# Two-layer block with adaptive normalization: gated softmax attention, then mLSTM

A Trainium2 kernel in raw Bass, and a series of changes to it. Each change is traced through the code, then its result is given.

The kernel runs an attention layer and then an mLSTM layer over a stream of 256 tokens by 2048 features kept in SBUF. The sync engine loads weight granules into the five slots of `raw`; the scalar engine copies each into `w_hi`, the vector engine subtracts to get `w_lo`, and the tensor engine forms the products with these weights in three passes from the high and low halves of weights and activations. The semaphores `raw_in`, `hi_ready`, `lo_ready` and `granule_used` pass each slot from one engine to the next. The activations `h_hi` and `h_lo` come from the normalized, turned and modulated input `xn`, through views of one shared buffer `work`. GpSimd computes small powers and spreads `a_row` over all partitions through a DRAM scratch tensor.

## The inputs

The reference program's inputs, by name, type and shape:

~~~text
x: float32 [1, 256, 2048]
c: float32 [1, 2048]
norm_w: float32 [2, 2048]
ada_w: float32 [2, 2048, 6144]
ada_b: float32 [2, 6144]
att_w_in: float32 [1, 2048, 8192]
att_q_norm: float32 [1, 128]
att_k_norm: float32 [1, 128]
att_w_out: float32 [1, 2048, 2048]
mlstm_w_in: float32 [1, 2048, 16400]
mlstm_gate_b: float32 [1, 16]
mlstm_conv_w: float32 [1, 4, 4096]
mlstm_norm_w: float32 [1, 4096]
mlstm_w_out: float32 [1, 4096, 2048]
~~~

## The kernel

This version passes the check below. Parts that the changes do not touch are left out, as marked.

~~~python
from contextlib import ExitStack
import concourse.bass as bass
from concourse import mybir
ALU = mybir.AluOpType
ACT = mybir.ActivationFunctionType
AX = mybir.AxisListType
F32 = mybir.dt.float32
F32R = mybir.dt.float32r
BF16 = mybir.dt.bfloat16
P = 128
D = 2048
SEQ = 256
NT = SEQ // P
KT = D // P
EPS = 1e-6
H0, HD = 16, 128
G0 = 4
HG = H0 // G0
H1, DK, DV = 8, 256, 512
QK1 = H1 * DK
VW1 = H1 * DV
TAPS = 4
SCALE0 = float(HD) ** -0.5
SCALE1 = float(DK) ** -0.5
MASKED = -1e36
NC = 512
KG = 2
UNIT = KT // KG
BODY = 5 * UNIT
HEAD = 4 * UNIT
LEAD = 5
ADA_SLOTS = 4
ADA_START = 8
CHUNKS = D // NC
Q_, K_, V_, Z_, O_ = range(5)
def unit0(u, g, places):
    return [(u, g, r) for r in places]
BLOCKS0 = [
# ... lines 39 to 43 left out
    + [(Q_, 0, 5), (K_, 0, 5), (V_, 0, 4), (V_, 0, 5)],
    unit0(Q_, 0, (6, 7)) + unit0(K_, 0, (6, 7)) + unit0(V_, 0, (6, 7)) + unit0(Z_, 0, (6, 7))
    + unit0(Z_, 1, range(4, 8)) + unit0(Z_, 2, (6, 7)) + unit0(V_, 1, (6, 7)),
]
START = sum(len(b) for b in BLOCKS0)
GROUP0 = [0, START, START + 3 * UNIT, START + 7 * UNIT]
LAST0 = GROUP0[G0 - 1] + BODY
def order0():
    out = [g for b in BLOCKS0 for g in b]
    for g in range(1, G0):
        out += [(u, g, r) for u in ((Q_, K_), (Q_, K_, V_), (Q_, K_, V_, Z_))[g - 1] for r in range(UNIT)]
        out += [(O_, g - 1, r) for r in range(UNIT)]
    return out + [(O_, G0 - 1, r) for r in range(UNIT)]
ORDER0 = order0()
NG0 = len(ORDER0)
IN0 = 12
def in_parts(u, g):
    return (u == Z_ and g < G0 - 1) or (u == V_ and g == 1)
GATE_STEP, F_ROW = 24, 64
GATE_M = F_ROW + H1
GATE_W = GATE_STEP * (KT - 1) + GATE_M
C_ID, C_TRI, C_MASK, C_COS, C_SIN = 0, P, 3 * P, 4 * P, 4 * P + NT * HD
C_ALL = 4 * P + 2 * NT * HD
def build(nc, x, c, norm_w, ada_w, ada_b, att_w_in, att_q_norm, att_k_norm, att_w_out,
          mlstm_w_in, mlstm_gate_b, mlstm_conv_w, mlstm_norm_w, mlstm_w_out, consts, out):
# ... lines 69 to 77 left out
    with ctx:
        def sb(name, shape, dt=F32):
            return ctx.enter_context(nc.sbuf_tensor(name, shape, dt))
        raw = sb("raw", [P, LEAD, KG * NC])
        w_hi = sb("w_hi", [P, LEAD, KG * NC], F32R)
        w_lo = sb("w_lo", [P, LEAD, KG * NC], F32R)
        h_hi = sb("h_hi", [P, KT, SEQ], F32R)
        h_lo = sb("h_lo", [P, KT, SEQ], F32R)
        with ExitStack() as opening_only:
            ada_more = opening_only.enter_context(nc.sbuf_tensor("ada_more", [P, 2, 2, NC], F32))
        y_hi = sb("y_hi", [P, 4, SEQ], F32R)
        y_lo = sb("y_lo", [P, 4, SEQ], F32R)
        stream = sb("stream", [P, NT, D])
        ada_raw = sb("ada_raw", [P, ADA_SLOTS, 2, NC])
        ada_acc = sb("ada_acc", [P, 2, 2, NC])
        ada_bias = sb("ada_bias", [P, 2, NC])
        gate = sb("gate", [P, D])
        scale_c = sb("scale_c", [P, 2, KT])
        shift_c = sb("shift_c", [P, 2, KT])
        cond = sb("cond", [P, KT])
        const = sb("const", [P, C_COS])
        mask_b = sb("mask_b", [P, P], BF16)
        ident_b = sb("ident_b", [P, P], BF16)
        ones = sb("ones", [P, P])
        neg_half = sb("neg_half", [P, 16])
        eps_c = sb("eps_c", [P, 16])
        per_hd = sb("per_hd", [P, 16])
        per_dv = sb("per_dv", [P, NT])
        norm_c = sb("norm_c", [P, 2 * KT])
        vnorm_c = sb("vnorm_c", [P, VW1 // P])
        conv_c = sb("conv_c", [P, 2 * QK1 // P, TAPS])
        with ExitStack() as layer0_only:
            rope_a, rope_b = (layer0_only.enter_context(nc.sbuf_tensor(n, [P, 2, NT, HD], F32))
# ... lines 111 to 116 left out
        a_dram = nc.dram_tensor("a_scratch", (H1, SEQ), F32, kind="Internal").ap()
        stat = sb("stat", [P, 112])
        with ExitStack() as shared_space:
            work = shared_space.enter_context(nc.sbuf_tensor("work", [P, 9728 + 4 * (SEQ + 3)], F32))
# ... lines 121 to 125 left out
        pT1_lo = sb("pT1_lo", [P, 3 * P], F32R)
        sb("work_rest", [P, 4 * (SEQ + 3)])
        def part(a, n, pat=None, **kw):
            v = work[:, a:a + n]
            return v.rearrange(pat, **kw) if pat else v
        xn = part(0, 4096, "p (t n) -> p t n", t=NT)
        conv_rows = raw[:].rearrange("p l n -> p (l n)")[0:TAPS, 0:2 * QK1]
        qk_norm = part(8192, 256, "p (s d) -> p s d", s=2)
        trig = part(8448, 512, "p (s t d) -> p s t d", s=2, t=NT)
        rows_c = work[0:KT, 8960:9088]
        rows_n = work[0:2 * KT, 9088:9216]
        rows_v = work[0:VW1 // P, 9216:9344]
        h_full = part(4096, 1024, "p (b n) -> p b n", b=2)
        qk_in = part(0, 2048, "p (s t h d) -> p s t h d", s=2, t=NT, h=HG)
        qkT = part(0, 2048, "p (h s t) -> p h s t", h=HG, s=2)
        rot = part(2048, 2048, "p (s t h d) -> p s t h d", s=2, t=NT, h=HG)
        pT0 = part(2048, 1536, "p (h n) -> p h n", h=HG)
        swapped = part(4096, 1024, "p (t h d) -> p t h d", t=NT, h=HG)
        v0 = part(5120, 1024, "p (t n) -> p t n", t=NT)
        p0 = part(7168, 1536, "p (h n) -> p h n", h=HG)
        dump0 = part(7168, 1024, "p (t h d) -> p t h d", t=NT, h=HG)
        y0 = part(8704, 1024, "p (t n) -> p t n", t=NT)
        z_work = part(6144, 1024, "p (t n) -> p t n", t=NT)
        z0 = [z_work, gate[:, 0:NT * NC].rearrange("p (t n) -> p t n", t=NT),
              gate[:, NT * NC:2 * NT * NC].rearrange("p (t n) -> p t n", t=NT), z_work]
        v_pad = part(9728, 1024, "p (t n) -> p t n", t=NT)
        v_of = [v0, v_pad, v0, v0]
        parts = [z0[0], z0[1], z0[2], v_pad]
# ... lines 154 to 200 left out
        both = [ctx.enter_context(nc.psum_tensor(f"proj{a}", [P, NT, NC], F32)) for a in range(2)]
        mixes = [ctx.enter_context(nc.psum_tensor(f"mix{a}", [P, 2, NC], F32)) for a in range(2)]
        proj = [[both[a][:, t, :] for t in range(NT)] for a in range(2)]
        mix = [mixes[i // 2][:, i % 2, :] for i in range(4)]
        def sem(name):
            return ctx.enter_context(nc.semaphore(name))
# ... lines 207 to 252 left out
        raw_in = [ctx.enter_context(nc.semaphore(f"raw_in{i}")) for i in range(LEAD)]
        ada_in = [ctx.enter_context(nc.semaphore(f"ada_in{i}")) for i in range(ADA_START)]
        def wait(eng, sem, value):
            if not isinstance(value, int) or value > 0:
                eng.wait_ge(sem, value)
        def number(it, c):
            return it * BODY + c
        def two_loads(n):
            later = n - NG0 - HEAD
            return NG0 <= n < NG0 + UNIT or 0 <= later < (H1 - 1) * BODY and later % BODY < UNIT
        def fills(it, c):
            if isinstance(it, int):
                it, c = 0, number(it, c)
            same = range(c % LEAD, c + 1, LEAD)
            body = range(NG0 + HEAD, NG0 + HEAD + UNIT)
            return it * (BODY // LEAD + sum(n % LEAD == c % LEAD for n in body)) + sum(1 + two_loads(n) for n in same)
        MOD, GATE = 0, 1
        ADA_LATE = 4 * KT
        ADA_GATE0 = ADA_LATE + 4 * KT
        ADA_GATE1 = ADA_GATE0 + 2 * KT
        SUM_AFTER = {10: 1, 21: 2, 36: 3}
        SUM_MOD1 = {70: 4, 87: 5, 95: 6, 110: 7}
        Z_COPIES = ((0, 3), (1, 6), (2, 9), (3, 13))
        Z_ADDS = ((0, 17, z_copied, 1), (1, 20, z_copied, 2), (2, 27, z_copied, 3), (3, 32, z_copied, 4),
                  (0, 35, z_added, 1), (0, 47, z_added, 5), (1, 51, z_added, 2), (2, 53, z_added, 3),
                  (3, 55, z_added, 4))
        X_AFTER = {3: [0, 1], 4: [2, 3]}
        X_AGAIN = 147
# ... lines 281 to 291 left out
        def ada_at(count, span):
            at = {}
            for a in range(count):
                at.setdefault(a * span // count, []).append(a)
            return at
        AT_GATE1 = [{11 + a: [a] for a in range(KT)}, ada_at(KT, 25)]
        SUM_GATE1 = [(28, 0), (29, 1)]
        def in0(g, u):
            return (0, 3, 5, 8)[g] + u + 1
        def late0(g):
            return 1 if g == 1 else 0
        def pair0(u, g, r):
            if u == O_:
                a = r // 2 + (g == 0)
            elif g == 0 and u < V_:
                a = u
            elif g == 0 and u == V_:
                return mixes[0]
            elif in_parts(u, g):
                if r < 6 and not (g == 1 and u == Z_ and r >= 4) or (u, g) == (Z_, 0):
                    return mixes[1]
                a = (u, g) == (Z_, 2)
            else:
                a = u + (g < 3)
            return both[a % 2]
        def load_raw(sp, it, c, src):
            wait(sp, lo_ready, number(it, c) - LEAD + 1)
            sp.dma_start(raw[:, c % LEAD, :].rearrange("p (t n) -> p t n", t=KG), src
                         ).then_inc(raw_in[c % LEAD], 16)
        def load0(sp, c):
            u, g, r = ORDER0[c]
            if u == O_:
                load_out(sp, w_out0, g, 0, c, r)
            else:
                load_raw(sp, 0, c, w_in0[:, KG * r:KG * r + KG, u * D + g * NC:u * D + (g + 1) * NC])
        def load_in1(sp, h, it, c, i):
            u, t0 = i // UNIT, KG * (i % UNIT)
            if u == 0:
                wait(sp, lo_ready, number(it, c) - LEAD + 1)
                dst = raw[:, c % LEAD, :].rearrange("p (t j n) -> p t j n", t=KG, j=2)
                for j in range(2):
                    sp.dma_start(dst[:, :, j, :], w_in1[:, t0:t0 + KG, bass.ds(h * DK + j * QK1, DK)]
                                 ).then_inc(raw_in[c % LEAD], 16)
            else:
                load_raw(sp, it, c, w_in1[:, t0:t0 + KG, bass.ds(2 * QK1 + (u - 1) * VW1 + h * DV, NC)])
        def load_out(sp, w, g, it, c, q):
            t0 = KG * (q % 2)
            load_raw(sp, it, c, w[:, bass.ds(g * 4 + t0, KG), (q // 2) * NC:(q // 2 + 1) * NC])
        def slot_of(n):
            return n % (ADA_START if n < ADA_LATE else ADA_SLOTS)
        def slot_fills(n):
            if n < ADA_LATE:
                return n // ADA_START + 1
            return ADA_LATE // ADA_START + (n - ADA_LATE) // ADA_SLOTS + 1
        def load_ada(sp, n):
# ... lines 347 to 352 left out
            if n % KT == 0:
                wait(sp, ada_tile, n - KT + 1)
                bias = ada_bias[0:1] if kind == MOD else ada_bias[0:1].rearrange("p s n -> p (s n)")
                sp.dma_start(bias, ada_rows[layer:layer + 1, cols[0], cols[1]]).then_inc(ada_bias_in, 16)
            wait(sp, ada_tile, n + 1 - (ADA_START if n < ADA_LATE + ADA_SLOTS else ADA_SLOTS))
            dst = ada_slot[slot_of(n)]
            if kind == GATE:
# ... lines 360 to 369 left out
        def sp_program(sp):
# ... lines 371 to 382 left out
            for i in range(-LEAD, NG0 - LEAD):
# ... lines 384 to 386 left out
                if i == 20:
                    sp.dma_start(trig, consts[:, C_COS:C_ALL].rearrange("p (s t d) -> p s t d", s=2, t=NT)
                                 ).then_inc(norms_in, 16)
                    for j, w in enumerate((att_q_norm, att_k_norm)):
                        sp.dma_start(qk_norm[:, j, :], w[0:1, :].to_broadcast([P, HD])).then_inc(norms_in, 16)
                if i == START:
                    for j, row in enumerate((0, F_ROW)):
# ... lines 394 to 410 left out
            sp_group1(sp, H1 - 2)
            base = NG0 + HEAD + (H1 - 1) * BODY
            for q in range(UNIT):
                load_out(sp, w_out1, H1 - 1, 0, base + q, q)
            for q in range(CHUNKS):
                sp.wait_ge(out_evac, 2 + CHUNKS * (G0 + H1 - 1) + q + 1)
                sp.dma_start(out_v[:, :, q * NC:(q + 1) * NC], stream[:, :, q * NC:(q + 1) * NC]
                             ).then_inc(stored, 16)
            sp.wait_ge(stored, 16 * CHUNKS)
        def hi(act, it, c):
            act.wait_ge(raw_in[c % LEAD], fills(it, c) * 16)
            wait(act, granule_used, number(it, c) - LEAD + 1)
            act.activation(w_hi[:, c % LEAD, :], raw[:, c % LEAD, :], ACT.Copy).then_inc(hi_ready, 1)
        def squares(act, layer, q):
            if layer == 0:
                act.wait_ge(x_in, 16 * CHUNKS)
            else:
                act.wait_ge(x1_chunk, q + 1)
            for t in range(1 if layer and q == CHUNKS - 1 else NT):
                act.activation(xn[:, t, q * NC:(q + 1) * NC], stream[:, t, q * NC:(q + 1) * NC],
                               ACT.Square, scale=float(D) ** -0.5, accum_out=xsq[:, t, q:q + 1]
                               ).then_inc(xsq_ready, 1)
        def norm_act(act, layer):
            act.wait_ge(xrs_step, layer + 1)
            for q in range(CHUNKS):
# ... lines 436 to 438 left out
                act.activation(xn[:, 0, q * NC:(q + 1) * NC], stream[:, 0, q * NC:(q + 1) * NC],
                               ACT.Copy, scale=xrs[:, 0:1]).then_inc(xn_act, 1)
        def turn_bank(layer, q):
            return mix[q % 4] if layer or q < 4 else proj[q // 2 % 2][q % 2]
        def xnT_evac(act, q):
            act.wait_ge(ht_done, q + 1)
            act.activation(xnT[:, 2 * q:2 * q + 2, :].rearrange("p k s -> p (k s)"), turn_bank(0, q)[:], ACT.Copy
                           ).then_inc(xnT_act, 1)
        def by_both(layer, q):
            return q % 2 == 1 if layer else q == 0
        def h_make(act, layer, q):
            act.wait_ge(mod_out, q // 2 + 1 if layer == 0 else 2 * CHUNKS)
            if layer:
                act.wait_ge(ht_done, UNIT + q + 1)
            else:
                act.wait_ge(xnT_act, q + 1)
            wait(act, h_ready, UNIT * layer + q - 1)
            for k in range(2):
                kt = 2 * q + k
                src = turn_bank(layer, q)[:, k * SEQ:(k + 1) * SEQ] if layer else xnT[:, kt, :]
                op = act.activation(h_hi[:, kt, :], src, ACT.Identity, scale=scale_c[:, layer, kt:kt + 1],
                                    bias=shift_c[:, layer, kt:kt + 1])
                if by_both(layer, q):
                    op.then_inc(h_act, 1)
                    continue
                act.activation(h_full[:, q % 2, k * SEQ:(k + 1) * SEQ], src, ACT.Identity,
                               scale=scale_c[:, layer, kt:kt + 1],
                               bias=shift_c[:, layer, kt:kt + 1]).then_inc(h_act, 1)
        def z_copy(act, j, c):
            act.wait_ge(granule_used, c + 1)
            act.activation(parts[j], mixes[1][:], ACT.Copy).then_inc(z_copied, 1)
        def z_silu(act):
            for g in range(G0 - 1):
                act.wait_ge(z_added, 6 + g)
                act.activation(z0[g], z0[g], ACT.Silu).then_inc(z_ready, 1)
        def q_evac(act, g, c):
            wait(act, s0_done, g)
            qk_evac(act, g, 0, c)
        def qk_evac(act, g, u, c):
            act.wait_ge(granule_used, c + 1)
            ps = pair0(u, g, UNIT - 1)
            act.activation(qk_in[:, u].rearrange("p t h d -> p t (h d)"), ps[:], ACT.Copy)
            wait(act, in_evac, in0(g, u) - 1)
            for t in range(NT):
                for h in range(HG):
# ... lines 484 to 486 left out
            op.then_inc(in_evac, 1)
        def vz_evac(act, g, u, c, dst, func=ACT.Copy):
            act.wait_ge(granule_used, c + 1)
            act.activation(dst, pair0(u, g, UNIT - 1)[:], func).then_inc(in_evac, 1)
        def copy_evac(act, u, end, dst, func=ACT.Copy):
            act.wait_ge(granule_used, end)
            act.activation(dst, both[u % 2][:], func).then_inc(in_evac, 1)
        def qkT_evac(act, g):
            act.wait_ge(qkt_done, g + 1)
            for i in range(2):
                op = act.activation(qkT[:, 2 * i:2 * i + 2].rearrange("p h s t -> p h (s t)"), mixes[i][:], ACT.Copy)
            op.then_inc(qkT_ready, 1)
# ... lines 499 to 507 left out
        def pT0_evac(act, g):
            act.wait_ge(pt0_done, g + 1)
            for i in range(2):
                op = act.activation(pT0[:, 2 * i:2 * i + 2, :], mixes[i][:, :, 0:3 * P], ACT.Copy)
            op.then_inc(pT0_ready, 1)
# ... lines 513 to 521 left out
        def gate_evac(act, bank, b):
            act.wait_ge(gate_summed, b + 1)
            act.activation(gate[:, (b % CHUNKS) * NC:(b % CHUNKS + 1) * NC], mix[bank][:], ACT.Copy
                           ).then_inc(gate_out, 1)
        def qk_copy(act, h, end):
            act.wait_ge(granule_used, end)
            act.activation(qk_tok, both[0][:], ACT.Copy).then_inc(in_evac, 1)
        def conv_in(act, h):
            act.wait_ge(qk_turned, h + 1)
            act.activation(qk_pad[:, :, TAPS - 1:], mixes[1][:].rearrange("p b (j t) -> p (b j) t", j=2), ACT.Copy
                           ).then_inc(qk_padded, 1)
        def silu_qk(act, h):
            act.wait_ge(conv_step, 16 * h + 16)
            act.activation(cv.rearrange("p j t -> p (j t)"), cv.rearrange("p j t -> p (j t)"), ACT.Silu
                           ).then_inc(qk1_ready, 1)
# ... lines 537 to 545 left out
        def pT1_evac(act, h):
            act.wait_ge(pt1_done, h + 1)
            act.activation(pT1_hi[:], mix[1][:, 0:3 * P], ACT.Copy).then_inc(pT1_hi_ready, 1)
        def v1_evac(act, h, end):
            act.wait_ge(granule_used, end)
            act.activation(v1_hi[:], both[1][:], ACT.Copy).then_inc(v1_hi_ready, 1)
        def squares1(act, h):
            act.wait_ge(pv1_done, h + 1)
            for t in range(NT):
                op = act.activation(y1[:, t, :], mix[2 + t][:], ACT.Square, accum_out=ss1[:, t:t + 1])
            op.then_inc(sq1_ready, 1)
        def act_group1(act, h, it, base):
            def end(u):
                return number(it, base + UNIT * (u + 1))
            return {7: [lambda: qk_copy(act, h, end(0))],
                    8: [lambda: conv_in(act, h)],
                    13: [lambda: silu_qk(act, h)],
                    14: [lambda: decay1(act, h)],
                    15: [lambda: v1_evac(act, h, end(1))],
                    18: [lambda: pT1_evac(act, h)],
                    20: [lambda: squares1(act, h)],
                    23: [lambda: copy_evac(act, 2, end(2), o1, ACT.Sigmoid)],
                    31: [lambda: copy_evac(act, 3, end(3), z1, ACT.Silu)]}
        def run(eng, prepare, it, base, n, tasks, start=0, first={}):
            for i in range(start, n):
                for task in first.get(i, []):
                    task()
                prepare(eng, it, base + i + LEAD)
                for task in tasks.get(i, []):
                    task()
        def merged(*tables):
            out = {}
            for t in tables:
                for i, tasks in t.items():
                    out.setdefault(i, []).extend(tasks)
            return out
        def gate_tasks(fn, places, b0):
            return {p: [lambda j=j, bank=bank: fn(bank, b0 + j)] for j, (p, bank) in enumerate(places)}
        def act_program(act):
            act.wait_ge(consts_in, 16)
            act.activation(mask_b[:], const[:, C_MASK:C_MASK + P], ACT.Copy)
            act.activation(ident_b[:], ident, ACT.Copy).then_inc(masks_ready, 1)
            act.wait_ge(rows_turned, 1)
            act.activation(cond[:], proj[1][0][:, 0:KT], ACT.Silu).then_inc(cond_ready, 1)
            for q in range(CHUNKS):
                squares(act, 0, q)
# ... lines 592 to 594 left out
            layer0 = merged(
# ... lines 596 to 610 left out
                 GROUP0[3] + 34: [lambda: y_hi_act(act, 3, None, y_hi_last)]},
                {LAST0 + 2 * q + 3: [lambda q=q: squares(act, 1, q)] for q in range(CHUNKS - 1)},
                gate_tasks(lambda bank, b: gate_evac(act, bank, b), SUM_GATE0, 0))
            run(act, hi, 0, 0, NG0, layer0, -LEAD, {i: [lambda j=j, i=i: z_copy(act, j, i)] for j, i in Z_COPIES})
            squares(act, 1, CHUNKS - 1)
            norm_act(act, 1)
            for q in range(4, UNIT):
                h_make(act, 1, q)
            run(act, hi, 0, NG0, HEAD, merged(
                {8: [lambda: gates_evac(act), lambda: gates_log(act)], 12: [lambda: floor_exp(act)]},
                act_group1(act, 0, 0, NG0),
                gate_tasks(lambda bank, b: gate_evac(act, bank, b), SUM_GATE1, CHUNKS)))
            run(act, hi, 0, NG0 + HEAD, BODY, merged(
                {1: [lambda: y_hi_act(act, G0, 0)]}, act_group1(act, 1, 0, NG0 + HEAD),
                gate_tasks(lambda bank, b: gate_evac(act, bank, b), SUM_GATE1, CHUNKS + 2)))
            with act.Fori(1, H1 - 2) as it:
                run(act, hi, it, NG0 + HEAD, BODY, merged(
                    {1: [lambda: y_hi_act(act, it + G0, it)]}, act_group1(act, it + 1, it, NG0 + HEAD)))
            it = H1 - 2
            run(act, hi, it, NG0 + HEAD, BODY, merged(
                {1: [lambda: y_hi_act(act, it + G0, it)],
                 34: [lambda: y_hi_act(act, G0 + H1 - 1, H1 - 1, y_hi_last)]},
                act_group1(act, H1 - 1, it, NG0 + HEAD)))
            run(act, hi, 0, NG0 + HEAD + (H1 - 1) * BODY, UNIT - LEAD, {})
        def lo(dve, it, c):
            dve.wait_ge(hi_ready, number(it, c) + 1)
            dve.tensor_tensor(w_lo[:, c % LEAD, :], raw[:, c % LEAD, :], w_hi[:, c % LEAD, :].bitcast(F32),
                              ALU.subtract).then_inc(lo_ready, 1)
        def take_ada(dve, n):
            dve.wait_ge(ada_in[slot_of(n)], slot_fills(n) * 16)
            t, flat = n % KT, "p s n -> p (s n)"
            w, sum_ = ada_slot[slot_of(n)].rearrange(flat), ada_acc[:, n // KT % 2].rearrange(flat)
            if t:
                dve.wait_ge(ada_tile, n)
                other = sum_
            else:
                if n >= ADA_GATE1:
                    dve.wait_ge(gate_summed, 2 * ((n - ADA_GATE1) // KT + 1))
                else:
                    wait(dve, ada_summed, n // KT - 1)
                dve.wait_ge(ada_bias_in, (n // KT + 1) * 16)
                other = ada_bias[:].rearrange(flat)
            dve.scalar_tensor_tensor(out=sum_, in0=w, scalar=cond[:, t:t + 1], in1=other,
                                     op0=ALU.mult, op1=ALU.add).then_inc(ada_tile, 1)
        def mod_evac(dve, bank, k, layer, b):
            dve.wait_ge(ada_summed, k + 1)
            at = slice(b * 4 + layer * KT, b * 4 + layer * KT + 4)
            dve.tensor_copy(shift_flat[:, at], mix[bank][:, 0:4])
            dve.scalar_tensor_tensor(out=scale_flat[:, at], in0=mix[bank][:, 4:8], scalar=1.0, in1=norm_c[:, at],
                                     op0=ALU.add, op1=ALU.mult).then_inc(mod_out, 1)
        def z_add(dve, j, c, sem_, value):
            dve.wait_ge(granule_used, c + 1)
            dve.wait_ge(sem_, value)
            dve.tensor_tensor(parts[j], pair0(*ORDER0[c])[:], parts[j], ALU.add).then_inc(z_added, 1)
        def norm_sum(dve, layer):
            dve.wait_ge(xsq_ready, NT * CHUNKS * (layer + 1) - layer)
            if layer:
                dve.wait_ge(xsq_dve, 1)
            dve.wait_ge(half_set, 1)
            dve.tensor_reduce(xss, xsq, AX.X, ALU.add).then_inc(xss_ready, 1)
# ... lines 671 to 678 left out
        def h_rest(dve, layer, q):
            if by_both(layer, q):
                if layer:
                    dve.wait_ge(ht_done, UNIT + q + 1)
                else:
                    dve.wait_ge(mod_out, 1)
                    dve.wait_ge(xnT_act, q + 1)
                for k in range(2):
                    kt = 2 * q + k
                    src = turn_bank(1, q)[:, k * SEQ:(k + 1) * SEQ] if layer else xnT[:, kt, :]
                    if layer:
                        dve.wait_ge(h_act, KT + 2 * (q + 1))
                    op = dve.tensor_scalar(h_full[:, q % 2, k * SEQ:(k + 1) * SEQ], src,
                                           scale_c[:, layer, kt:kt + 1], shift_c[:, layer, kt:kt + 1], ALU.mult, ALU.add)
                op.then_inc(h_full_ready, 1)
                dve.wait_ge(h_full_ready, layer + layer * (q // 2) + 1)
            dve.wait_ge(h_act, KT * layer + 2 * (q + 1))
            dve.tensor_tensor(h_lo[:, 2 * q:2 * q + 2, :].rearrange("p k t -> p (k t)"), h_full[:, q % 2, :],
                              h_hi[:, 2 * q:2 * q + 2, :].rearrange("p k t -> p (k t)").bitcast(F32),
                              ALU.subtract).then_inc(h_ready, 1)
        def rope_tables(dve):
            dve.wait_ge(norms_in, 48)
            half = HD // 2
            for i in range(2):
                for t in range(NT):
                    dve.tensor_tensor(rope_a[:, i, t, :], trig[:, 0, t, :], qk_norm[:, i, :], ALU.mult)
                    dve.tensor_tensor(rope_b[:, i, t, 0:half], trig[:, 1, t, 0:half], qk_norm[:, i, half:HD], ALU.mult)
                    op = dve.tensor_tensor(rope_b[:, i, t, half:HD], trig[:, 1, t, half:HD], qk_norm[:, i, 0:half],
                                           ALU.mult)
            op.then_inc(rope_table, 1)
        def rope(dve, g, u):
            half = HD // 2
            dve.wait_ge(in_evac, in0(g, u))
            wait(dve, rope_done, 2 * g + u)
            if u == 0:
                wait(dve, pv0_done, g)
            src, dst = qk_in[:, u], rot[:, u]
            a = rope_a[:, u].rearrange("p t (o d) -> p t o d", o=1)
# ... lines 717 to 744 left out
        def inv0(dve, g):
            dve.wait_ge(p0_ready, g + 1)
            dve.reciprocal(inv_sum, row_sum).then_inc(inv0_ready, 1)
# ... lines 748 to 774 left out
        def gate_both(q):
            return gate[:, q * NC:(q + 1) * NC].rearrange("p (o n) -> p o n", o=1).to_broadcast([P, NT, NC])
        def out_evac0(dve, o, q, c):
            dve.wait_ge(granule_used, c + 1)
            dve.wait_ge(out_evac, o * CHUNKS + (q + 2))
            x_q = stream[:, :, q * NC:(q + 1) * NC]
            dve.tensor_tensor(x_q, pair0(O_, o, 2 * q)[:], x_q, ALU.add).then_inc(out_evac, 1)
        def out_evac1(dve, o, q, end):
            dve.wait_ge(granule_used, end)
            dve.wait_ge(out_evac, o * CHUNKS + (q + 2))
            dve.tensor_tensor(scaled, both[q % 2][:], gate_both(q), ALU.mult).then_inc(out_part, 1)
# ... lines 786 to 796 left out
        def layer0_end(dve, q, c):
            dve.wait_ge(granule_used, c + 1)
            dve.wait_ge(x1_sum, q + 1)
            last = ada_raw[:, q]
# ... lines 801 to 804 left out
        def square_last(dve):
            q = CHUNKS - 1
            dve.wait_ge(x1_chunk, CHUNKS)
            x_t = stream[:, 1, q * NC:(q + 1) * NC]
            dve.scalar_tensor_tensor(out=xn[:, 1, q * NC:(q + 1) * NC], in0=x_t, scalar=1.0 / D, in1=x_t,
                                     op0=ALU.mult, op1=ALU.mult, accum_out=xsq[:, 1, q:q + 1]).then_inc(xsq_dve, 1)
# ... lines 811 to 842 left out
        def v1_rest(dve, h):
            dve.wait_ge(v1_hi_ready, h + 1)
            dve.tensor_tensor(v1_lo[:], both[1][:], v1_hi[:].bitcast(F32), ALU.subtract).then_inc(in_evac, 1)
        def pT1_rest(dve, h):
            dve.wait_ge(pT1_hi_ready, h + 1)
            dve.tensor_tensor(pT1_lo[:], mix[1][:, 0:3 * P], pT1_hi[:].bitcast(F32), ALU.subtract).then_inc(pT1_ready, 1)
# ... lines 849 to 855 left out
        def y1_out(dve, h):
            dve.wait_ge(y_part, h + 1)
            dve.wait_ge(in_evac, 4 * h + (IN0 + 4))
            for t in range(NT):
                op = dve.tensor_tensor(y1[:, t, :], y1[:, t, :], z1[:, t, :], ALU.mult)
            op.then_inc(y_done, 1)
        def gate_part(g, i):
            first = i * F_ROW
            most = g[:, first:first + GATE_STEP * (KT - 1)].rearrange("p (t g) -> p t g", g=GATE_STEP)
            return most[:, :, 0:H1], g[:, first + GATE_STEP * (KT - 1):first + GATE_STEP * (KT - 1) + H1]
        def gate_raw(i):
            return gate_w[:, 0:KT - 1, i * H1:(i + 1) * H1], gate_w[:, KT - 1, i * H1:(i + 1) * H1]
# ... lines 868 to 874 left out
        def gates_lo(dve):
            dve.wait_ge(gate_hi_ready, 1)
            for i in range(2):
                for lo_part, hi_part, w in zip(gate_part(gate_lo, i), gate_part(gate_hi, i), gate_raw(i)):
                    op = dve.tensor_tensor(lo_part, w, hi_part.bitcast(F32), ALU.subtract)
            op.then_inc(gate_lo_ready, 1)
        def gates_evac(act):
            act.wait_ge(gates_done, 1)
            act.activation(f_row, mix[0][F_ROW:F_ROW + H1, 0:SEQ], ACT.Identity, bias=gate_b[F_ROW:F_ROW + H1, :])
            act.activation(i_row, mix[0][0:H1, 0:SEQ], ACT.Identity, bias=gate_b[0:H1, :]).then_inc(g_act, 1)
        def gates_log(act):
            act.wait_ge(g_step, 1)
            act.activation(e_row, e_row, ACT.Exp).then_inc(g_act, 1)
            act.wait_ge(g_act, 2)
            act.activation(e_row, e_row, ACT.Ln, bias=ones[0:H1, 0:1]).then_inc(g_act, 1)
        def floor_exp(act):
            act.wait_ge(m_done, 1)
            act.activation(neg_m_flat, mix[2][:, 0:16], ACT.Copy, scale=-1.0).then_inc(neg_m_ready, 1)
            act.activation(floor_m[:].rearrange("p t h -> p (t h)"), mix[2][:, 16:32], ACT.Exp, scale=-1.0
                           ).then_inc(floor_ready, 1)
        def gates_a(dve):
            dve.wait_ge(g_act, 1)
            dve.scalar_tensor_tensor(out=e_row, in0=f_row, scalar=-1.0, in1=f_row, op0=ALU.mult, op1=ALU.min
                                     ).then_inc(g_step, 1)
        def gates_rows(dve):
            dve.wait_ge(g_act, 3)
            dve.scalar_tensor_tensor(out=log_f, in0=f_row, scalar=0.0, in1=e_row, op0=ALU.min, op1=ALU.subtract
                                     ).then_inc(row_step, 1)
            dve.wait_ge(row_step, 1)
            dve.tensor_tensor_scan(out=cum_f, data0=log_f, data1=log_f, initial=0.0, op0=ALU.add, op1=ALU.min
                                   ).then_inc(row_step, 1)
            dve.wait_ge(row_step, 2)
            dve.tensor_tensor(a_row, i_row, cum_f, ALU.subtract).then_inc(row_step, 1)
            dve.wait_ge(row_step, 3)
            dve.tensor_tensor_scan(out=m_row, data0=a_row, data1=a_row, initial=0.0, op0=ALU.max, op1=ALU.max
                                   ).then_inc(row_step, 1)
            dve.wait_ge(row_step, 4)
            dve.tensor_tensor(m_tot, cum_f, m_row, ALU.add).then_inc(row_step, 1)
        def bc_mask(dve):
            dve.wait_ge(a_in, 16)
            below = const[:, C_MASK:C_MASK + P].rearrange("p (o n) -> p o n", o=1).to_broadcast([P, H1, P])
            dve.tensor_tensor(a_bc[:, :, 0:P], a_bc[:, :, P:2 * P], below, ALU.add)
            dve.tensor_tensor(a_bc[:, :, 2 * P:3 * P], a_bc[:, :, 2 * P:3 * P], below, ALU.add).then_inc(bc_masked, 1)
        def dve_group1(dve, h, y_at):
            return merged({9 + tap: [lambda tap=tap: conv(dve, h, tap)] for tap in range(TAPS)},
                          {15: [lambda: p1_out(dve, h), lambda: v1_rest(dve, h)],
                           18: [lambda: pT1_rest(dve, h)], 25: [lambda: y1_part(dve, h)], y_at: [lambda: y1_out(dve, h)]})
# ... lines 922 to 976 left out
            def evacs1(it):
                return {HEAD + 2 * q + 1: [lambda q=q: out_evac1(dve, it + G0, q, number(it, NG0 + HEAD + HEAD + 2 * q + 2))]
                        for q in range(CHUNKS)}
# ... lines 980 to 997 left out
        def gpsimd_program(pool):
# ... lines 999 to 1008 left out
            def norm_power(layer):
                pool.wait_ge(xss_ready, layer + 1)
                pool.tensor_tensor(xrs, xss, neg_half[:, 0:2], ALU.pow).then_inc(xrs_step, 1)
# ... lines 1012 to 1018 left out
                pool.wait_ge(in_evac, in0(g, 1))
                pool.tensor_tensor(qk_rs, qk_ss, per_hd[:], ALU.mult).then_inc(qk_rs_step, 1)
                pool.wait_ge(qk_rs_step, 3 * g + 1)
                pool.tensor_tensor(qk_rs, qk_rs, eps_c[:], ALU.add).then_inc(qk_rs_step, 1)
                pool.wait_ge(qk_rs_step, 3 * g + 2)
                pool.tensor_tensor(qk_rs, qk_rs, neg_half[:, 0:16], ALU.pow).then_inc(qk_rs_step, 1)
            pool.wait_ge(pv0_done, 2)
            pool.memset(qk_pad[:, :, 0:TAPS - 1], 0.0).then_inc(pad_zeroed, 1)
            norm_power(1)
            pool.wait_ge(row_step, 3)
            pool.dma_start(a_dram, a_row).then_inc(a_stored, 16)
            pool.wait_ge(a_stored, 16)
            pool.dma_start(a_bc[:, :, P:3 * P], a_dram.rearrange("(o h) n -> o h n", o=1).to_broadcast([P, H1, SEQ])
                           ).then_inc(a_in, 16)
            with pool.Fori(0, H1) as h:
                pool.wait_ge(sq1_ready, h + 1)
                pool.wait_ge(den_step, 3 * h + 3)
                pool.tensor_tensor(t1, inv1, inv1, ALU.mult).then_inc(coef_step, 1)
                for n, (operand, op) in enumerate(((ss1, ALU.mult), (per_dv[:], ALU.mult),
                                                   (eps_c[:, 0:NT], ALU.add), (neg_half[:, 0:NT], ALU.pow))):
                    pool.wait_ge(coef_step, 6 * h + (n + 1))
                    pool.tensor_tensor(t1, t1, operand, op).then_inc(coef_step, 1)
                pool.wait_ge(coef_step, 6 * h + 5)
                pool.tensor_tensor(coef1, t1, inv1, ALU.mult).then_inc(coef_step, 1)
        def slot(w, c, k):
            return w[:, c % LEAD, k * NC:(k + 1) * NC]
        def three(pe, out_, a_hi, a_lo, b_hi, b_lo, start, stop, **kw):
            pe.matmul(out_, a_hi, b_hi, start=start, stop=False, **kw)
            pe.matmul(out_, a_hi, b_lo, start=False, stop=False, **kw)
            return pe.matmul(out_, a_lo, b_hi, start=False, stop=stop, **kw)
        def unit_wait(pe, n, u, o):
            wait(pe, in_evac, n - 1)
            if u < 2:
                pe.wait_ge(out_evac, o * CHUNKS + (1 + u))
        def granule0(pe, c):
            u, g, r = ORDER0[c]
            pe.wait_ge(lo_ready, c + 1)
            ps = pair0(u, g, r)
            if in_parts(u, g):
                first, last = ORDER0[c - 1][:2] != (u, g), ORDER0[c + 1][:2] != (u, g)
            else:
                first, last = r == 0, r == UNIT - 1
            for k in range(KG):
                kt = KG * r + k
                for t in range(NT):
                    a, b = h_hi[:, kt, t * P:(t + 1) * P], h_lo[:, kt, t * P:(t + 1) * P]
                    op = three(pe, ps[:, t, :], a, b, slot(w_hi, c, k), slot(w_lo, c, k),
                               first and k == 0, last and k == KG - 1)
            op.then_inc(granule_used, 1)
        def claim0(pe, c):
            u, g, r = ORDER0[c]
            if c < START:
                pe.wait_ge(h_ready, r + 1)
                for first, sem_, value in ((2, mod_out, 1), (5, z_copied, 1), (8, z_copied, 2), (12, mod_out, 2),
# ... lines 1073 to 1077 left out
            elif u == O_:
                if r % 2 == 0:
                    if r >= 4 or g == G0 - 1:
                        pe.wait_ge(out_evac, g * CHUNKS + r // 2 + 1)
                    elif g == G0 - 2:
                        pe.wait_ge(in_evac, in0(G0 - 1, V_ + r // 2))
                    else:
                        pe.wait_ge(in_evac, in0(g + 1, (Q_, K_)[g] + r // 2))
# ... lines 1086 to 1092 left out
        def granule_in(pe, it, c, u, r, banks=None):
            pe.wait_ge(lo_ready, number(it, c) + 1)
            for k in range(KG):
                kt = KG * r + k
                for t in range(NT):
                    a, b = h_hi[:, kt, t * P:(t + 1) * P], h_lo[:, kt, t * P:(t + 1) * P]
                    op = three(pe, (banks or proj[u % 2])[t][:], a, b, slot(w_hi, c, k), slot(w_lo, c, k),
                               kt == 0, kt == KT - 1)
            op.then_inc(granule_used, 1)
        def granule_out(pe, o, it, c, q, n=None, y_hi=y_hi, y_lo=y_lo, ps=None):
            j = q // 2
            pe.wait_ge(lo_ready, number(it, c) + 1)
            if q == 0:
                pe.wait_ge(y_lo_ready, o + 1)
# ... lines 1107 to 1113 left out
            for k in range(KG):
                f = KG * (q % 2) + k
                for t in range(NT):
                    a, b = y_hi[:, f, t * P:(t + 1) * P], y_lo[:, f, t * P:(t + 1) * P]
                    op = three(pe, ps[:, t, :], a, b, slot(w_hi, c, k), slot(w_lo, c, k), f == 0, f == 3)
            op.then_inc(granule_used, 1)
        def turn_rows(pe):
            pe.wait_ge(consts_in, 16)
# ... lines 1122 to 1149 left out
        def gate_sum(pe, bank, b):
            first = (ADA_GATE0 if b < CHUNKS else ADA_GATE1) // KT
            pe.wait_ge(ada_tile, (first + b % CHUNKS // 2 + 1) * KT)
            op = pe.matmul(mix[bank][:], ones[:], ada_acc[:, b // 2 % 2, b % 2, :], start=True, stop=True)
            op.then_inc(gate_summed, 1)
        def turn_qk0(pe, g, free, count):
            pe.wait_ge(rope_done, 2 * g + 2)
            wait(pe, y_lo_ready, g)
            pe.wait_ge(free, count)
            if g == 0:
                pe.wait_ge(in_evac, in0(0, V_))
            for h in range(HG):
                for u in range(2):
# ... lines 1163 to 1165 left out
        def masked(pe, bank):
            return pe.matmul(bank, ident_b[:], mask_b[:], start=False, stop=True)
# ... lines 1168 to 1183 left out
        def pv0(pe, g):
# ... lines 1185 to 1187 left out
            else:
                pe.wait_ge(in_evac, in0(g, V_))
            v = v_of[g]
            for h in range(HG):
# ... lines 1192 to 1205 left out
        def sum_behind(pe, bank_sem, count, sum_, *args):
            pe.wait_ge(bank_sem, count)
            sum_(pe, *args)
# ... lines 1209 to 1223 left out
        def turn_m(pe):
            pe.wait_ge(row_step, 5)
            pe.wait_ge(qk_padded, 1)
            for i, row in enumerate((m_row, m_tot)):
# ... lines 1228 to 1243 left out
        def turn_p1(pe, h):
            pe.wait_ge(p1_ready, h + 1)
            for i in range(3):
                op = pe.transpose(mix[1][:, i * P:(i + 1) * P], p1[:, i * P:(i + 1) * P], ident)
            op.then_inc(pt1_done, 1)
# ... lines 1249 to 1256 left out
        def pe_group1(pe, h):
            return {8: [lambda: turn_qk1(pe, h)], 15: [lambda: scores1(pe, h)], 18: [lambda: turn_p1(pe, h)],
                    20: [lambda: pv1(pe, h)]}
# ... lines 1260 to 1272 left out
        def pe_program(pe):
# ... lines 1274 to 1283 left out
            mod_sum(pe, 3, 0, 0)
            pe.wait_ge(xnT_act, UNIT)
            free = [(y_lo_ready, G0 - 1)] * 2 + [(y_lo_ready, G0)] * 2
            sum_free = {10: (z_copied, 3), 21: (z_added, 2), 36: (z_added, 5), 70: (y_lo_ready, 1), 87: (pT0_ready, 2),
# ... lines 1288 to 1312 left out
            def rest_of_h(i):
                if 0 < i < 5:
                    turn_x(pe, 1, i + 3)
                pe.wait_ge(h_ready, UNIT + i + 1)
            for q in range(4):
                turn_x(pe, 1, q)
# ... lines 1319 to 1341 left out
        def _(sp):
            sp_program(sp)
        @block.scalar
        def _(act):
            act_program(act)
        @block.vector
        def _(dve):
            dve_program(dve)
        @block.gpsimd
        def _(pool):
            gpsimd_program(pool)
        @block.tensor
        def _(pe):
            pe_program(pe)
_INS = ["x", "c", "norm_w", "ada_w", "ada_b", "att_w_in", "att_q_norm", "att_k_norm", "att_w_out",
# ... lines 1357 to 1373 left out
def kernel(**inputs):
# ... lines 1375 to 1380 left out
    args = [nc.dram_tensor(n, a.shape, mybir.dt.from_np(a.dtype), kind="ExternalInput").ap()
            for n, a in arrays.items()]
    out = nc.dram_tensor("out_0", (1, SEQ, D), F32, kind="ExternalOutput").ap()
# ... lines 1384 to 1387 left out
~~~

## The check

Each version is built for the chip and then run in the instruction-level simulator with its race detector on. The run must end, and the outputs must be finite and agree with the reference within bounds. A version can fail by a data race (a PSUM bank conflict among them), a semaphore race, a deadlock, NaN or inf, wrong values, a read of memory that it has not written, or a refusal by the build. The simulator fills memory that was never written with NaN and refuses most reads of bytes that still belong to an earlier tile.

## Change 1, to the kernel above

This one passes the check and is taken as given; a later change starts from it.

~~~diff
--- before.py
+++ after.py
@@ -887,6 +887,13 @@
             act.activation(e_row, e_row, ACT.Exp).then_inc(g_act, 1)
             act.wait_ge(g_act, 2)
             act.activation(e_row, e_row, ACT.Ln, bias=ones[0:H1, 0:1]).then_inc(g_act, 1)
+        def a_store(act):
+            act.wait_ge(row_step, 3)
+            act.dma_start(a_dram, a_row).then_inc(a_stored, 16)
+        def a_spread(act):
+            act.wait_ge(a_stored, 16)
+            act.dma_start(a_bc[:, :, P:3 * P], a_dram.rearrange("(o h) n -> o h n", o=1).to_broadcast([P, H1, SEQ])
+                          ).then_inc(a_in, 16)
         def floor_exp(act):
             act.wait_ge(m_done, 1)
             act.activation(neg_m_flat, mix[2][:, 0:16], ACT.Copy, scale=-1.0).then_inc(neg_m_ready, 1)
~~~

## Change 2, on top of change 1

This one passes the check and is taken as given; a later change starts from it.

~~~diff
--- before.py
+++ after.py
@@ -617,7 +617,8 @@
             for q in range(4, UNIT):
                 h_make(act, 1, q)
             run(act, hi, 0, NG0, HEAD, merged(
-                {8: [lambda: gates_evac(act), lambda: gates_log(act)], 12: [lambda: floor_exp(act)]},
+                {8: [lambda: gates_evac(act), lambda: gates_log(act)], 9: [lambda: a_store(act)],
+                 10: [lambda: a_spread(act)], 12: [lambda: floor_exp(act)]},
                 act_group1(act, 0, 0, NG0),
                 gate_tasks(lambda bank, b: gate_evac(act, bank, b), SUM_GATE1, CHUNKS)))
             run(act, hi, 0, NG0 + HEAD, BODY, merged(
@@ -1032,11 +1033,6 @@
             pool.wait_ge(pv0_done, 2)
             pool.memset(qk_pad[:, :, 0:TAPS - 1], 0.0).then_inc(pad_zeroed, 1)
             norm_power(1)
-            pool.wait_ge(row_step, 3)
-            pool.dma_start(a_dram, a_row).then_inc(a_stored, 16)
-            pool.wait_ge(a_stored, 16)
-            pool.dma_start(a_bc[:, :, P:3 * P], a_dram.rearrange("(o h) n -> o h n", o=1).to_broadcast([P, H1, SEQ])
-                           ).then_inc(a_in, 16)
             with pool.Fori(0, H1) as h:
                 pool.wait_ge(sq1_ready, h + 1)
                 pool.wait_ge(den_step, 3 * h + 3)
~~~

## Change 3, on top of change 2

~~~diff
--- before.py
+++ after.py
@@ -56,6 +56,7 @@
     return out + [(O_, G0 - 1, r) for r in range(UNIT)]
 ORDER0 = order0()
 NG0 = len(ORDER0)
+PLAIN = [c for c in range(START) if ORDER0[c][:2] == (V_, 0) and ORDER0[c][2] < 6]
 IN0 = 12
 def in_parts(u, g):
     return (u == Z_ and g < G0 - 1) or (u == V_ and g == 1)
@@ -136,6 +137,9 @@
         rows_n = work[0:2 * KT, 9088:9216]
         rows_v = work[0:VW1 // P, 9216:9344]
         h_full = part(4096, 1024, "p (b n) -> p b n", b=2)
+        h_whole = part(0, 4096, "p (q n) -> p q n", q=UNIT)
+        def h_of(layer, q):
+            return h_full[:, q % 2] if layer else h_whole[:, q]
         qk_in = part(0, 2048, "p (s t h d) -> p s t h d", s=2, t=NT, h=HG)
         qkT = part(0, 2048, "p (h s t) -> p h s t", h=HG, s=2)
         rot = part(2048, 2048, "p (s t h d) -> p s t h d", s=2, t=NT, h=HG)
@@ -319,6 +323,8 @@
             sp.dma_start(raw[:, c % LEAD, :].rearrange("p (t n) -> p t n", t=KG), src
                          ).then_inc(raw_in[c % LEAD], 16)
         def load0(sp, c):
+            if c - LEAD in PLAIN:
+                sp.wait_ge(granule_used, c - LEAD + 1)
             u, g, r = ORDER0[c]
             if u == O_:
                 load_out(sp, w_out0, g, 0, c, r)
@@ -417,7 +423,12 @@
                 sp.dma_start(out_v[:, :, q * NC:(q + 1) * NC], stream[:, :, q * NC:(q + 1) * NC]
                              ).then_inc(stored, 16)
             sp.wait_ge(stored, 16 * CHUNKS)
+        def plain(it, c):
+            return isinstance(it, int) and it == 0 and c in PLAIN
         def hi(act, it, c):
+            if plain(it, c):
+                act.sem_inc(hi_ready, 1)
+                return
             act.wait_ge(raw_in[c % LEAD], fills(it, c) * 16)
             wait(act, granule_used, number(it, c) - LEAD + 1)
             act.activation(w_hi[:, c % LEAD, :], raw[:, c % LEAD, :], ACT.Copy).then_inc(hi_ready, 1)
@@ -461,7 +472,7 @@
                 if by_both(layer, q):
                     op.then_inc(h_act, 1)
                     continue
-                act.activation(h_full[:, q % 2, k * SEQ:(k + 1) * SEQ], src, ACT.Identity,
+                act.activation(h_of(layer, q)[:, k * SEQ:(k + 1) * SEQ], src, ACT.Identity,
                                scale=scale_c[:, layer, kt:kt + 1],
                                bias=shift_c[:, layer, kt:kt + 1]).then_inc(h_act, 1)
         def z_copy(act, j, c):
@@ -635,6 +646,9 @@
             run(act, hi, 0, NG0 + HEAD + (H1 - 1) * BODY, UNIT - LEAD, {})
         def lo(dve, it, c):
             dve.wait_ge(hi_ready, number(it, c) + 1)
+            if plain(it, c):
+                dve.sem_inc(lo_ready, 1)
+                return
             dve.tensor_tensor(w_lo[:, c % LEAD, :], raw[:, c % LEAD, :], w_hi[:, c % LEAD, :].bitcast(F32),
                               ALU.subtract).then_inc(lo_ready, 1)
         def take_ada(dve, n):
@@ -689,12 +703,12 @@
                     src = turn_bank(1, q)[:, k * SEQ:(k + 1) * SEQ] if layer else xnT[:, kt, :]
                     if layer:
                         dve.wait_ge(h_act, KT + 2 * (q + 1))
-                    op = dve.tensor_scalar(h_full[:, q % 2, k * SEQ:(k + 1) * SEQ], src,
+                    op = dve.tensor_scalar(h_of(layer, q)[:, k * SEQ:(k + 1) * SEQ], src,
                                            scale_c[:, layer, kt:kt + 1], shift_c[:, layer, kt:kt + 1], ALU.mult, ALU.add)
                 op.then_inc(h_full_ready, 1)
                 dve.wait_ge(h_full_ready, layer + layer * (q // 2) + 1)
             dve.wait_ge(h_act, KT * layer + 2 * (q + 1))
-            dve.tensor_tensor(h_lo[:, 2 * q:2 * q + 2, :].rearrange("p k t -> p (k t)"), h_full[:, q % 2, :],
+            dve.tensor_tensor(h_lo[:, 2 * q:2 * q + 2, :].rearrange("p k t -> p (k t)"), h_of(layer, q),
                               h_hi[:, 2 * q:2 * q + 2, :].rearrange("p k t -> p (k t)").bitcast(F32),
                               ALU.subtract).then_inc(h_ready, 1)
         def rope_tables(dve):
@@ -1057,6 +1071,14 @@
             u, g, r = ORDER0[c]
             pe.wait_ge(lo_ready, c + 1)
             ps = pair0(u, g, r)
+            if c in PLAIN:
+                pe.wait_ge(raw_in[c % LEAD], fills(0, c) * 16)
+                for k in range(KG):
+                    for t in range(NT):
+                        op = pe.matmul(ps[:, t, :], h_whole[:, r, k * SEQ + t * P:k * SEQ + (t + 1) * P],
+                                       raw[:, c % LEAD, k * NC:(k + 1) * NC], start=r == 0 and k == 0, stop=False)
+                op.then_inc(granule_used, 1)
+                return
             if in_parts(u, g):
                 first, last = ORDER0[c - 1][:2] != (u, g), ORDER0[c + 1][:2] != (u, g)
             else:
~~~

The change multiplies the `PLAIN` granules in one pass from `raw` and `h_whole`, with bare `sem_inc` instructions raising `hi_ready` and `lo_ready` in place of the split. Two things are to be checked: whether `h_whole` is written only after `xn` in the same columns has been read, and whether each count of `hi_ready` and `lo_ready` still means that all earlier copies and subtractions have finished.

Layer 0 writes `h_whole` behind `mod_out`: `h_make` waits for `q // 2 + 1`, `h_rest` for 1. The first sum behind that count is `mod_sum(pe, 3, 0, 0)`, and the next line, `pe.wait_ge(xnT_act, UNIT)`, needs all eight turns of `xn`. They stand in front of the sum, and matmuls end in program order, so `xn` has been read.

For a `PLAIN` granule `hi` issues `act.sem_inc(hi_ready, 1)` with no wait. By the Trainium skill's page "PSUM — Partial Sum Buffer", the sequencer runs such an instruction once earlier ones are dispatched, not complete. With `START` at 56 and a last block of 16, `(V_, 0, 4)` is granule 38, behind `(K_, 0, 5)` at 37. `hi` of 37 waits for `granule_used` of 33, which puts the vector engine past `hi_ready` of 33 and no further. With only the copy of 37 still in flight, `hi_ready` is 37; the bare increment makes it 38, and `lo` of granule 37 passes while `w_hi` slot 2 is being written. That wait can be met by either increment.

`dve.sem_inc(lo_ready, 1)` has the same fault, but it stands behind the wait on `hi_ready`.

Verdict: it fails with a semaphore race.

Result: the version failed with a semaphore race.

~~~text
SemaphoreRace: Activation (I-1522) increments semaphore 114:hi_ready from 10 to 11 and is not ordered after DVE (I-3186)'s wait for it >= 6, which can be met by Activation (I-1507) (incremented it to 6) and also by this update: on hardware the wait may pass after either.
~~~

## Change 4, to the kernel above

This one passes the check and is taken as given; some later changes start from it.

~~~diff
--- before.py
+++ after.py
@@ -56,6 +56,7 @@
     return out + [(O_, G0 - 1, r) for r in range(UNIT)]
 ORDER0 = order0()
 NG0 = len(ORDER0)
+PLAIN = [c for c in range(START) if ORDER0[c][:2] == (V_, 0) and ORDER0[c][2] < 6]
 IN0 = 12
 def in_parts(u, g):
     return (u == Z_ and g < G0 - 1) or (u == V_ and g == 1)
@@ -95,6 +96,7 @@
         scale_c = sb("scale_c", [P, 2, KT])
         shift_c = sb("shift_c", [P, 2, KT])
         cond = sb("cond", [P, KT])
+        passed = sb("passed", [P, 2 * len(PLAIN)])
         const = sb("const", [P, C_COS])
         mask_b = sb("mask_b", [P, P], BF16)
         ident_b = sb("ident_b", [P, P], BF16)
@@ -136,6 +138,9 @@
         rows_n = work[0:2 * KT, 9088:9216]
         rows_v = work[0:VW1 // P, 9216:9344]
         h_full = part(4096, 1024, "p (b n) -> p b n", b=2)
+        h_whole = part(0, 4096, "p (q n) -> p q n", q=UNIT)
+        def h_of(layer, q):
+            return h_full[:, q % 2] if layer else h_whole[:, q]
         qk_in = part(0, 2048, "p (s t h d) -> p s t h d", s=2, t=NT, h=HG)
         qkT = part(0, 2048, "p (h s t) -> p h s t", h=HG, s=2)
         rot = part(2048, 2048, "p (s t h d) -> p s t h d", s=2, t=NT, h=HG)
@@ -319,6 +324,8 @@
             sp.dma_start(raw[:, c % LEAD, :].rearrange("p (t n) -> p t n", t=KG), src
                          ).then_inc(raw_in[c % LEAD], 16)
         def load0(sp, c):
+            if c - LEAD in PLAIN:
+                sp.wait_ge(granule_used, c - LEAD + 1)
             u, g, r = ORDER0[c]
             if u == O_:
                 load_out(sp, w_out0, g, 0, c, r)
@@ -417,7 +424,14 @@
                 sp.dma_start(out_v[:, :, q * NC:(q + 1) * NC], stream[:, :, q * NC:(q + 1) * NC]
                              ).then_inc(stored, 16)
             sp.wait_ge(stored, 16 * CHUNKS)
+        def plain(it, c):
+            return isinstance(it, int) and it == 0 and c in PLAIN
         def hi(act, it, c):
+            if plain(it, c):
+                act.wait_ge(raw_in[c % LEAD], fills(it, c) * 16)
+                wait(act, granule_used, number(it, c) - LEAD + 1)
+                act.activation(passed[:, PLAIN.index(c):PLAIN.index(c) + 1], cond[:, 0:1], ACT.Copy).then_inc(hi_ready, 1)
+                return
             act.wait_ge(raw_in[c % LEAD], fills(it, c) * 16)
             wait(act, granule_used, number(it, c) - LEAD + 1)
             act.activation(w_hi[:, c % LEAD, :], raw[:, c % LEAD, :], ACT.Copy).then_inc(hi_ready, 1)
@@ -461,7 +475,7 @@
                 if by_both(layer, q):
                     op.then_inc(h_act, 1)
                     continue
-                act.activation(h_full[:, q % 2, k * SEQ:(k + 1) * SEQ], src, ACT.Identity,
+                act.activation(h_of(layer, q)[:, k * SEQ:(k + 1) * SEQ], src, ACT.Identity,
                                scale=scale_c[:, layer, kt:kt + 1],
                                bias=shift_c[:, layer, kt:kt + 1]).then_inc(h_act, 1)
         def z_copy(act, j, c):
@@ -688,12 +702,12 @@
                     src = turn_bank(1, q)[:, k * SEQ:(k + 1) * SEQ] if layer else xnT[:, kt, :]
                     if layer:
                         dve.wait_ge(h_act, KT + 2 * (q + 1))
-                    op = dve.tensor_scalar(h_full[:, q % 2, k * SEQ:(k + 1) * SEQ], src,
+                    op = dve.tensor_scalar(h_of(layer, q)[:, k * SEQ:(k + 1) * SEQ], src,
                                            scale_c[:, layer, kt:kt + 1], shift_c[:, layer, kt:kt + 1], ALU.mult, ALU.add)
                 op.then_inc(h_full_ready, 1)
                 dve.wait_ge(h_full_ready, layer + layer * (q // 2) + 1)
             dve.wait_ge(h_act, KT * layer + 2 * (q + 1))
-            dve.tensor_tensor(h_lo[:, 2 * q:2 * q + 2, :].rearrange("p k t -> p (k t)"), h_full[:, q % 2, :],
+            dve.tensor_tensor(h_lo[:, 2 * q:2 * q + 2, :].rearrange("p k t -> p (k t)"), h_of(layer, q),
                               h_hi[:, 2 * q:2 * q + 2, :].rearrange("p k t -> p (k t)").bitcast(F32),
                               ALU.subtract).then_inc(h_ready, 1)
         def rope_tables(dve):
@@ -1054,6 +1068,14 @@
             u, g, r = ORDER0[c]
             pe.wait_ge(lo_ready, c + 1)
             ps = pair0(u, g, r)
+            if c in PLAIN:
+                pe.wait_ge(raw_in[c % LEAD], fills(0, c) * 16)
+                for k in range(KG):
+                    for t in range(NT):
+                        op = pe.matmul(ps[:, t, :], h_whole[:, r, k * SEQ + t * P:k * SEQ + (t + 1) * P],
+                                       raw[:, c % LEAD, k * NC:(k + 1) * NC], start=r == 0 and k == 0, stop=False)
+                op.then_inc(granule_used, 1)
+                return
             if in_parts(u, g):
                 first, last = ORDER0[c - 1][:2] != (u, g), ORDER0[c + 1][:2] != (u, g)
             else:
~~~

## Change 5, on top of change 4

~~~diff
--- before.py
+++ after.py
@@ -648,6 +648,9 @@
             run(act, hi, 0, NG0 + HEAD + (H1 - 1) * BODY, UNIT - LEAD, {})
         def lo(dve, it, c):
             dve.wait_ge(hi_ready, number(it, c) + 1)
+            if plain(it, c):
+                dve.tensor_copy(passed[:, PLAIN.index(c) + len(PLAIN):PLAIN.index(c) + len(PLAIN) + 1], cond[:, 0:1]).then_inc(lo_ready, 1)
+                return
             dve.tensor_tensor(w_lo[:, c % LEAD, :], raw[:, c % LEAD, :], w_hi[:, c % LEAD, :].bitcast(F32),
                               ALU.subtract).then_inc(lo_ready, 1)
         def take_ada(dve, n):
@@ -901,6 +904,13 @@
             act.activation(e_row, e_row, ACT.Exp).then_inc(g_act, 1)
             act.wait_ge(g_act, 2)
             act.activation(e_row, e_row, ACT.Ln, bias=ones[0:H1, 0:1]).then_inc(g_act, 1)
+        def a_store(act):
+            act.wait_ge(row_step, 3)
+            act.dma_start(a_dram, a_row).then_inc(a_stored, 16)
+        def a_spread(act):
+            act.wait_ge(a_stored, 16)
+            act.dma_start(a_bc[:, :, P:3 * P], a_dram.rearrange("(o h) n -> o h n", o=1).to_broadcast([P, H1, SEQ])
+                          ).then_inc(a_in, 16)
         def floor_exp(act):
             act.wait_ge(m_done, 1)
             act.activation(neg_m_flat, mix[2][:, 0:16], ACT.Copy, scale=-1.0).then_inc(neg_m_ready, 1)
~~~

The change has `lo` copy `cond` into a column of `passed` for each `PLAIN` granule instead of subtracting, and defines the functions `a_store` and `a_spread` for the scalar engine. Two things are to be checked: whether the columns of `passed` that `lo` writes are apart from those that `hi` writes, and whether the DMAs on `a_stored` and `a_in` are still issued once only.

`passed` has `2 * len(PLAIN)` columns. `hi` writes column `PLAIN.index(c)`, and `lo` writes that index plus `len(PLAIN)`; with `r` from 0 to 5 these are columns 0 to 5 and 6 to 11. No column has two writers. The source `cond` was written by the `ACT.Silu` at the head of `act_program`, and `lo` waits for `hi_ready` of `c + 1`, raised by a later activation of the same strict FIFO queue. The dropped subtraction leaves old bytes in a `w_lo` slot, but `granule0` returns for a `PLAIN` granule before it reaches `three`. `raw` is then read by the matmul alone, and `load0` refills the slot behind `granule_used` of `c - LEAD + 1`.

`a_store` and `a_spread` are defined and never put into a task table: the run's table still holds `gates_evac` and `gates_log` at 8 and `floor_exp` at 12. The DMAs that start are the two in `gpsimd_program`, each adding 16 once. So `pool.wait_ge(a_stored, 16)` and the `dve.wait_ge(a_in, 16)` in `bc_mask` each stand for one whole transfer.

Verdict: it passes the check.

Result: the version passed the check.

## Change 6, on top of change 4

~~~diff
--- before.py
+++ after.py
@@ -648,6 +648,9 @@
             run(act, hi, 0, NG0 + HEAD + (H1 - 1) * BODY, UNIT - LEAD, {})
         def lo(dve, it, c):
             dve.wait_ge(hi_ready, number(it, c) + 1)
+            if plain(it, c):
+                dve.tensor_copy(passed[:, PLAIN.index(c) + len(PLAIN):PLAIN.index(c) + len(PLAIN) + 1], cond[:, 0:1]).then_inc(lo_ready, 1)
+                return
             dve.tensor_tensor(w_lo[:, c % LEAD, :], raw[:, c % LEAD, :], w_hi[:, c % LEAD, :].bitcast(F32),
                               ALU.subtract).then_inc(lo_ready, 1)
         def take_ada(dve, n):
~~~

The change has `lo`, for each `PLAIN` granule, copy a column of `cond` into its own column in the second half of `passed` and raise `lo_ready` instead of subtracting. Two things are to be checked: whether no matmul reads a `w_lo` slot left unwritten by this path, and whether the columns of `passed` written by `lo` and by `hi` never coincide.

In `granule0` the branch `if c in PLAIN:` multiplies `h_whole` by `raw` and returns, so none of its matmuls takes `slot(w_lo, c, k)`. Every other granule waits for `lo_ready` of its own number plus one, and its own `lo` has written the full `w_lo[:, c % LEAD, :]` before that count, because the vector queue is strict FIFO and the new copy adds exactly one where the subtraction did. `plain` is true only for `it` of 0 and places below `START`, so layer 1 always subtracts. No stale or unwritten `w_lo` slot reaches a matmul. `raw` loses its vector reader; its remaining reader, the matmul, is covered by `sp.wait_ge(granule_used, c - LEAD + 1)` in `load0`.

`hi` writes columns `PLAIN.index(c)`, 0 to 5, and `lo` writes 6 to 11 of the 12 columns, one per granule. Nothing reads `passed`, so no two accesses to one column need ordering. The copy reads `cond`, written once at the start of `act_program`; `lo` comes behind `hi_ready` of `c + 1`, which an activation far behind that write raises. All operands are complete.

Verdict: it passes the check.

Result: the version passed the check.

## Change 7, on top of change 6

~~~diff
--- before.py
+++ after.py
@@ -475,7 +475,7 @@
                 if by_both(layer, q):
                     op.then_inc(h_act, 1)
                     continue
-                act.activation(h_of(layer, q)[:, k * SEQ:(k + 1) * SEQ], src, ACT.Identity,
+                act.activation(h_full[:, q % 2, k * SEQ:(k + 1) * SEQ], src, ACT.Identity,
                                scale=scale_c[:, layer, kt:kt + 1],
                                bias=shift_c[:, layer, kt:kt + 1]).then_inc(h_act, 1)
         def z_copy(act, j, c):
~~~

The change has `h_make` write its full-precision result to `h_full[:, q % 2]` in both layers, where it wrote to `h_of(layer, q)`. Two things are to be checked: whether `h_whole[:, q]` holds the values that `h_rest` and the `PLAIN` matmuls take from it in layer 0, and whether each half of `h_full` is rewritten only after its last read.

In layer 0 `by_both` is true for `q` of 0 only, so the `tensor_scalar` in `h_rest` still fills `h_whole[:, 0]`. For `q` from 1 to 7 the full value comes from the second activation in `h_make`, which now writes `h_full[:, q % 2]`, columns 4096 to 5119 of `work`. `h_whole[:, q]` for these `q`, columns 512 to 4095, keeps the bytes of `xn`, which `norm_act` and `norm_scale` wrote in full and which has tokens on the partitions. The subtraction reads `h_of(layer, q)`, so `h_lo` becomes `xn` minus `h_hi`. In `three` the high and low halves then add up against `w_hi` to `xn` in place of the modulated, turned value. The `PLAIN` matmuls with `r` of 1 to 5 take the same bytes directly.

In layer 0 nothing reads `h_full`, and in layer 1 `h_of` still gives `h_full`; there `wait(act, h_ready, UNIT * layer + q - 1)` puts each rewrite behind the subtraction of `q - 2`. The halves are safe. Everything read was written and ordered, so the layer 0 projections are finite and wrong.

Verdict: it gives wrong values.

Result: the version gave wrong values.

~~~text
output 0 (1, 256, 2048): relative error 1.178e+00 (under 2e-2 is asked for); farthest at (0, 20, 960): 20.72273063659668 for -259.7601013183594
~~~

## Change 8, on top of change 6

~~~diff
--- before.py
+++ after.py
@@ -705,7 +705,7 @@
                     src = turn_bank(1, q)[:, k * SEQ:(k + 1) * SEQ] if layer else xnT[:, kt, :]
                     if layer:
                         dve.wait_ge(h_act, KT + 2 * (q + 1))
-                    op = dve.tensor_scalar(h_of(layer, q)[:, k * SEQ:(k + 1) * SEQ], src,
+                    op = dve.tensor_scalar(h_full[:, q % 2, k * SEQ:(k + 1) * SEQ], src,
                                            scale_c[:, layer, kt:kt + 1], shift_c[:, layer, kt:kt + 1], ALU.mult, ALU.add)
                 op.then_inc(h_full_ready, 1)
                 dve.wait_ge(h_full_ready, layer + layer * (q // 2) + 1)
~~~

The change has the `tensor_scalar` in `h_rest` write to `h_full[:, q % 2]` in both layers, where it wrote to `h_of(layer, q)`. Two things are to be checked: whether this write to `h_full` is ordered against the other users of those bytes, and whether `h_of(0, 0)` holds the full value when the subtraction into `h_lo` and the `PLAIN` matmuls read it.

For layer 0 the `tensor_scalar` runs for `q` of 0 only and now writes columns 4096 to 4607 of `work`. `h_make` writes `h_whole` in that layer, so it leaves `h_full` alone. `dve.wait_ge(h_full_ready, ...)` asks for 1 and holds the vector engine until the write is complete. `swapped`, laid out by heads, reuses the columns in the attention, behind the query granules, which waited for `h_ready` up to 8. In layer 1 `h_of` already gave `h_full`. The write is ordered.

The subtraction reads `h_of(0, 0)`, which is `h_whole[:, 0]`, columns 0 to 511. `h_make` takes the `continue` for this `q` and writes only `h_hi`, so the moved `tensor_scalar` was the one line that put the full value there. The columns still hold `xn[:, 0, 0:512]`, written and finite, with tokens on the partitions. `h_lo` for row tiles 0 and 1 becomes `xn` minus `h_hi`, and the passes against `w_hi` add up to `xn` times `w_hi`. The `PLAIN` matmul with `r` of 0 multiplies those bytes too. Two of the sixteen row tiles are wrong in every layer 0 input projection.

Verdict: it gives wrong values.

Result: the version gave wrong values.

~~~text
output 0 (1, 256, 2048): relative error 1.168e+00 (under 2e-2 is asked for); farthest at (0, 133, 153): 105.68045806884766 for -183.87551879882812
~~~
